# A change to a kernel

A Trainium2 kernel in Tile. Each change is traced through the code before it is run; then its result is given, and at the end why.

## The inputs

From the reference program:

~~~python
D_MODEL = 1024
BATCH = 1
SEQ = 1024
DEPTH = 2
DEC_BATCH = 8
DEC_SEQ = 1
PAST_LEN = 4096
PAGE_SIZE = 128
N_A = DEPTH // 2
N_B = DEPTH - N_A
D_A = D_MODEL
DK_A = 128
H_A = D_A // DK_A
DV_A = D_A // H_A
CHUNK_A = 32
LB_FLOOR = 1e-30
H_B = D_MODEL // 128
NOPE = 128
ROPE_DIM = 64
V_DIM = 128
Q_LORA = 384
KV_LORA = 256
ROPE_THETA = 10000.0
Q_BLOCK = 128
SCALE = (NOPE + ROPE_DIM) ** -0.5
MASK_VALUE = -1e30
D_FF = ((8 * D_MODEL // 3 + 255) // 256) * 256
EPS = 1e-6
kernel_name = 'yoco_hgrn2_mla_decoder_step'
_drawn_inputs = setup_inputs
def setup_inputs(seed: int = 0) -> dict:
    key = jax.random.key(seed)
    ks = jax.random.split(key, 24)
    f32 = jnp.float32
    def nrm(k, shape, fan_in):
        return jax.random.normal(k, shape, f32) * (fan_in ** -0.5)
    def gain(k, shape):
        return 1.0 + 0.05 * jax.random.normal(k, shape, f32)
    n_pages = PAST_LEN // PAGE_SIZE
    n_used = DEC_BATCH * n_pages
    n_pool = n_used + max(1, n_used // 4)
    page_table = jax.random.permutation(ks[5], n_pool)[:n_used].reshape(DEC_BATCH, n_pages).astype(jnp.int32)
    return {
        'x_prompt': jax.random.normal(ks[0], (BATCH, SEQ, D_MODEL), f32),
        'x_sample': jax.random.normal(ks[1], (DEC_BATCH, DEC_SEQ, D_MODEL), f32),
        'state_hgrn': 0.3 * jax.random.normal(ks[2], (N_A, DEC_BATCH, H_A, DK_A, DV_A), f32),
        'cache_kv_latent': jax.random.normal(ks[3], (n_pool, PAGE_SIZE, KV_LORA), f32),
        'cache_k_rope': jax.random.normal(ks[4], (n_pool, PAGE_SIZE, ROPE_DIM), f32),
        'page_table': page_table,
        'norm_gains': gain(ks[6], (DEPTH, 4, D_MODEL)),
        'w_ffn_in': nrm(ks[7], (DEPTH, D_MODEL, 2 * D_FF), D_MODEL),
        'w_ffn_out': nrm(ks[8], (DEPTH, D_FF, D_MODEL), D_FF),
        'w_in_a': nrm(ks[9], (N_A, D_MODEL, 4 * D_A), D_MODEL),
        'lb_logits': 0.5 * jax.random.normal(ks[10], (N_A, D_A), f32),
        'g_norm_a': gain(ks[11], (N_A, D_A)),
        'w_out_a': nrm(ks[12], (N_A, D_A, D_MODEL), D_A),
        'kv_norm': gain(ks[13], (D_MODEL,)),
        'w_dkv': nrm(ks[14], (D_MODEL, KV_LORA + ROPE_DIM), D_MODEL),
        'kv_a_norm': gain(ks[15], (KV_LORA,)),
        'w_ukv': nrm(ks[16], (KV_LORA, H_B * (NOPE + V_DIM)), KV_LORA),
        'w_dq': nrm(ks[17], (N_B, D_MODEL, Q_LORA), D_MODEL),
        'q_a_norm': gain(ks[18], (N_B, Q_LORA)),
        'w_uq': nrm(ks[19], (N_B, Q_LORA, H_B * (NOPE + ROPE_DIM)), Q_LORA),
        'w_out_b': nrm(ks[20], (N_B, H_B * V_DIM, D_MODEL), H_B * V_DIM),
    }
def setup_inputs(seed=0):
    import zlib
    import numpy as np
    out = dict(_drawn_inputs(seed))
    spreads = {}
    factors = {}
    for name, (base, spread) in spreads.items():
        noise = np.random.default_rng([zlib.crc32(name.encode()), seed]).standard_normal(out[name].shape)
        drawn = base * np.exp(spread * noise) if base else spread * noise
        out[name] = jnp.asarray(drawn.astype(out[name].dtype))
    for name, factor in factors.items():
        out[name] = (out[name] * factor).astype(out[name].dtype)
    return out
~~~

## The kernel

This version passes the check below. Parts that the changes do not touch are left out, as marked.

~~~python
import itertools
from contextlib import ExitStack
import concourse.bass as bass
import concourse.tile as tile
from concourse import mybir
from concourse._compat import with_exitstack
F32 = mybir.dt.float32
F32R = mybir.dt.float32r
BF16 = mybir.dt.bfloat16
U8 = mybir.dt.uint8
I32 = mybir.dt.int32
AF = mybir.ActivationFunctionType
ALU = mybir.AluOpType
AX = mybir.AxisListType
P = 128
D = 1024
KC = D // P
SEQ = 1024
NB = 8
# ... lines 20 to 25 stand in the diff
EPS = 1e-6
LAT = 256
ROPE = 64
QL = 384
NPG = 32
PAGE = 128
SCALE = (128 + 64) ** -0.5
class Core:
    def __init__(self, ctx, tc, c):
        self.tc, self.nc, self.ctx = tc, tc.nc, ctx
        nc = self.nc
        tc.keep_in_program_order(nc.scalar.preload_act_table_set("natural_log_exp_and_others"))
        self.const = ctx.enter_context(tc.tile_pool(name="const", bufs=1))
        self.rp = ctx.enter_context(tc.tile_pool(name="rp", bufs=1))
        self.ps = ctx.enter_context(tc.tile_pool(name="ps", bufs=8, space=bass.MemoryType.PSUM))
        self.wp = ctx.enter_context(tc.tile_pool(name="wp", bufs=3))
        self.ident = self.const.tile([P, P], F32, name="ident")
        nc.sync.dma_start(out=self.ident, in_=c["ident"])
        self.one = self.const.tile([P, P], F32, name="one")
        nc.vector.memset(self.one, 1.0)
        self.one32 = self.const.tile([P, P], F32, name="one32")
        nc.vector.memset(self.one32, 1.0 / 32)
        self.eps = self.const.tile([P, 1], F32, name="eps")
        nc.vector.memset(self.eps, EPS)
        self.xpool = None
        self.early, self.ahead = [], {}
        self.accs = None
        self.pre = None
        self.open_x()
    def open_x(self):
        self.xh, self.xl = [None] * NS, [None] * NS
        self.xpool = self.right("xpool")
# ... lines 58 to 72 left out
    def right(self, name, bufs=1):
        st = ExitStack()
        return st, st.enter_context(self.tc.tile_pool(name=name, bufs=bufs, side="right", reuse_waits="tile"))
    def x_tiles(self, pool, spans):
        for s in spans:
            self.xh[s] = pool.tile([P, KC, W], F32R, name=f"xh{s}")
            self.xl[s] = pool.tile([P, KC, W], F32R, name=f"xl{s}")
# ... lines 80 to 84 left out
    def new_acc(self):
        return self.accs[1].tile([P, KC, W], F32, name="acc", tag="acc")
    def psum(self):
        return self.ps.tile([P, 512], F32, name="ps", tag="ps")
    def load_gains(self, rows, among):
# ... lines 90 to 92 left out
        cols = self.const.tile([P, n], F32, name="gains")
# ... lines 94 to 98 left out
        def turn():
            pt = self.psum()
            nc.tensor.transpose(pt[:, :n], nat[:n, :], self.ident[:n, :n])
            nc.vector.tensor_copy(cols, pt[:, :n])
        self.turn_gains = turn
        return cols
    def split(self, hi, lo, src, lo_eng=None):
        self.nc.scalar.copy(hi, src)
        (lo_eng or self.nc.vector).tensor_tensor(out=lo, in0=src, in1=hi, op=ALU.subtract)
    def weight(self, src, a, b, gain=None, pool=None, nb=2, place=None, eng=None):
        if self.early:
            return self.early.pop(0)
        nc = self.nc
        n = a * b
        raw = self.wp.tile([P, 1024], F32, name="raw", tag="raw", bufs=2)
        if place:
            wh, wl = place
        else:
            nb = 3 if pool is None else nb
            pool = pool or self.wp
            w = pool.tile([P, 2, 1024], F32R, name="w", tag="w", bufs=nb)
            wh, wl = w[:, 0], w[:, 1]
        rv = raw[:, :n].rearrange("p (a b) -> p a b", a=a)
        for dst, sp in (src if isinstance(src, list) else [(slice(0, b), src)]):
            nc.sync.dma_start(out=rv[:, :, dst], in_=sp)
        if gain is not None:
            nc.gpsimd.tensor_tensor(out=rv, in0=rv, in1=gain.unsqueeze(2).to_broadcast([P, a, b]), op=ALU.mult)
        nc.scalar.copy(wh[:, :n], raw[:, :n])
        eng = eng or (nc.vector if gain is not None else nc.gpsimd)
        for o in range(0, n, 512):
            sl = slice(o, min(o + 512, n))
            eng.tensor_tensor(out=wl[:, sl], in0=raw[:, sl], in1=wh[:, sl], op=ALU.subtract)
        return (wh[:, :n].rearrange("p (a b) -> p a b", a=a), wl[:, :n].rearrange("p (a b) -> p a b", a=a))
# ... lines 132 to 150 stand in the diff
        if (n, s) in self.ahead:
            return self.ahead.pop((n, s))
        pp = self.psum()[:, :W]
        self.mm3(pp, [((wt[0][:, j, :], wt[1][:, j, :]), self.xterm(j, s)) for j in range(KC)])
        return pp
    def rstd(self, pool, srcs, ones, n, out=None, tags=("rs_m", "rs_y", "rs_q"), exp=False):
        nc = self.nc
        pv = self.psum()[:, :W]
        for i, t in enumerate(srcs):
            nc.tensor.matmul(pv, lhsT=ones, rhs=t, start=i == 0, stop=i == len(srcs) - 1)
        m, y, q = (pool.tile([P, W], F32, name=i, tag=i) for i in tags)
        nc.scalar.activation(out=m, in_=pv, func=AF.Identity, scale=1.0 / n, bias=self.eps)
        if exp:
            nc.scalar.activation(out=y, in_=m, func=AF.Ln)
            nc.scalar.activation(out=y, in_=y, func=AF.Exp, scale=-0.5)
        else:
            nc.scalar.activation(out=y, in_=pv, func=AF.Abs_reciprocal_sqrt, scale=1.0 / n, bias=self.eps)
        nc.scalar.activation(out=q, in_=y, func=AF.Square)
        nc.vector.scalar_tensor_tensor(out=q, in0=q, scalar=-0.5, in1=m, op0=ALU.mult, op1=ALU.mult)
        out = y if out is None else out
        nc.vector.scalar_tensor_tensor(out=out, in0=q, scalar=1.5, in1=y, op0=ALU.add, op1=ALU.mult)
        yield
        return out
    def put_x(self, s, c, y, gain):
        nc = self.nc
        xh, xl = self.xh[s][:, c, :], self.xl[s][:, c, :]
        if gain is None:
            nc.scalar.copy(xh, y)
            nc.vector.tensor_tensor(out=xl, in0=y, in1=xh, op=ALU.subtract)
        else:
            nc.scalar.activation(out=xh, in_=y, func=AF.Copy, scale=gain[:, c:c + 1])
            nc.vector.scalar_tensor_tensor(out=xl, in0=y, scalar=gain[:, c:c + 1], in1=xh, op0=ALU.mult, op1=ALU.subtract)
    def new_r(self, s):
        return self.rp.tile([P, W], F32, name=f"r{s}", tag=f"r{s}")
class Squares:
    def __init__(self, k, pool, tag="sq", bufs=5, rev=0):
        self.rev = rev
        self.k, self.pool, self.tag, self.bufs, self.ready, self.n = k, pool, tag, bufs, [], 0
    def add(self, src, eng=None, place=None):
# ... lines 190 to 196 left out
    def flush(self):
        k = self.k
        while len(self.ready) >= 4:
            if self.n == 0:
                self.ps = k.psum()
            for i in (range(4), (3, 2, 1, 0), (3, 0, 1, 2), (1, 0, 3, 2))[self.rev]:
                k.nc.tensor.matmul(self.ps[32 * i:32 * i + 32, :W], lhsT=k.one[:, :32], rhs=self.ready[i], start=self.n == 0, stop=self.n == KC - 4, tile_position=(0, 32 * i))
            self.n += 4
            self.ready = self.ready[4:]
    def rstd(self, out=None, tags=("rs_m", "rs_y", "rs_q"), exp=False):
        self.flush()
        yield
        t = self.pool.tile([P, W], F32, name=tags[0], tag=tags[0])
        self.k.nc.scalar.copy(t, self.ps[:, :W])
        yield
        return (yield from self.k.rstd(self.pool, [t], self.k.one32, D, out, tags, exp))
def result(gen):
    while True:
        try:
            next(gen)
        except StopIteration as e:
            return e.value
KN = {
    'hgrn': {'first': (3, 1, 2, 3), 'lags': (1, 1), 'fp': 4, 'fs': 4, 'rev1': 0, 'rev2': 0, 'rate': 2, 'rate0': 0},
    'ffn0': {'first': (1, 1, 3, 4), 'lags': (1, 0), 'fp': 5, 'fs': 4, 'rev1': 0, 'rev2': 0, 'rate': 2, 'rate0': 0},
    'mla': {'first': (2, 1, 1, 4), 'lags': (1, 1), 'fp': 3, 'fs': 6, 'rev1': 3, 'rev2': 3, 'rate': 2, 'rate0': 0},
    'fills': (2, 3, 4, 5, 7, 8, 10, 11, 12, 13),
    'early': (8, 1),
    'ev': (0, 0, 1),
    'm1': 2,
    'm2': 3,
    'm3': 4,
    'hm': 2,
    'ho': 1,
    'groups': ((0, 4), (4, 7), (7, 8)),
    'brate': 2,
    'pace': (8, 26, 13),
    'ahead': 3,
# ... lines 235 to 241 stand in the diff
    def products(s):
        sq = Squares(k, pool, rev=kn['rev1'])
        for c in range(KC):
            outf(s, c)
            sq.add(acc[s][:, c:c + 1, :])
            if c == kn['fp']:
                sq.flush()
            yield sq
    def norm(s, sq):
        last = s == NS - 1
        for _ in range(lags[0]):
            yield
        r1 = yield from sq.rstd()
        s2 = Squares(k, pool, rev=kn['rev2'])
# ... lines 256 to 267 stand in the diff
            elif c < 2:
                ss.append(k.rp.tile([P, W], F32, name=f"ss{c}", tag=f"ss{c}"))
                nc.scalar.activation(out=ss[c], in_=y, func=AF.Square)
            else:
                nc.scalar.activation(out=xs, in_=y, func=AF.Square)
# ... lines 273 to 282 stand in the diff
    def catch_up(n):
        while behind and n:
            if next(behind[0], behind) is behind:
                behind.pop(0)
            n -= 1
    for s in range(NS):
# ... lines 289 to 297 stand in the diff
    catch_up(-1)
    return rs
EV = KN['ev']
def load_x(k, x_prompt, x_sample, g_next, x_d, tile_x, tile_y, pool):
    nc = k.nc
    tiles = [(t, o, min(P, W - o)) for t, o in enumerate(range(0, W, P))]
    xs, ys = {}, {}
    def fetch(s):
        xs[s] = []
        for t, o, n in tiles:
            t0 = s * W + o
            m = min(n, SEQ - t0)
            if s == 0:
                xt = k.x0[t]
            else:
                xt = tile_x()
                nc.sync.dma_start(out=xt[:m, :], in_=x_prompt[0, t0:t0 + m, :])
            if m < n:
                nc.sync.dma_start(out=xt[m:n, :], in_=x_sample[:, 0, :])
            xs[s].append(xt)
    def turn(s):
        y = ys[s] = tile_y()
        for t, o, n in tiles:
            for hf in range(2):
                pt = k.psum()
                for j in range(4):
                    c = 4 * hf + j
                    nc.tensor.transpose(pt[:, j * n:(j + 1) * n], xs[s][t][:n, c * P:(c + 1) * P], k.ident[:n, :n])
                pv = pt[:, :4 * n].rearrange("p (j n) -> p j n", j=4)
                (nc.scalar.copy if hf and EV[s] else nc.vector.tensor_copy)(y[:, 4 * hf:4 * hf + 4, o:o + n], pv)
# ... lines 328 to 368 left out
def finish_out(k, pool, outf, acc, g_post, x_d, y_prompt, y_sample):
    nc = k.nc
    tiles = [(t, o, min(P, W - o)) for t, o in enumerate(range(0, W, P))]
# ... lines 372 to 374 left out
    places = ("xh0", "xl0", "xh1")
    ys, sums, turned = {}, {}, {}
    def turn(s, c):
        i = next(i for i, (lo, hi) in enumerate(groups) if lo <= c < hi)
        lo, hi = groups[i]
# ... lines 380 to 383 left out
        for t, o, n in tiles:
# ... lines 385 to 387 left out
            if c == hi - 1:
                src, cols = turned[t][:n, :(hi - lo) * P], slice(lo * P, hi * P)
# ... lines 390 to 392 left out
    def close(s, xs):
# ... lines 394 to 398 left out
        nc.scalar.activation(out=y, in_=v, func=AF.Abs_reciprocal_sqrt, scale=1.0 / D, bias=k.eps)
        nc.vector.tensor_tensor(out=q, in0=y, in1=y, op=ALU.mult)
        nc.vector.scalar_tensor_tensor(out=q, in0=q, scalar=-0.5, in1=m, op0=ALU.mult, op1=ALU.mult)
        nc.vector.scalar_tensor_tensor(out=y, in0=q, scalar=1.5, in1=y, op0=ALU.add, op1=ALU.mult)
        for t, o, n in tiles:
            yt = ys[s][t][:n]
            for hf in range(2):
                yield
                pt = k.psum()
                for j in range(4):
                    nc.tensor.transpose(pt[:n, j * P:(j + 1) * P], xs[:, 4 * hf + j, o:o + n], k.ident)
                cols = slice(512 * hf, 512 * hf + 512)
                nc.vector.scalar_tensor_tensor(out=yt[:, cols], in0=yt[:, cols], scalar=y[:n, t:t + 1], in1=pt[:n, :], op0=ALU.mult, op1=ALU.add)
# ... lines 412 to 417 left out
    for s in range(NS):
        for c in range(KC):
            outf(s, c)
            if c == 0:
                xs = k.xpool[1].tile([P, KC, W], F32, name="xs", tag=places[s])
                nc.sync.dma_start(out=xs, in_=x_d[s])
            for _ in range(KN['brate'] if c and behind is not None else 0):
                next(behind, None)
            if c:
                turn(s, c - 1)
        for _ in behind or ():
            pass
# ... lines 430 to 489 stand in the diff
def out_chunk(k, wt, G, fs, s, dc):
    po = k.psum()[:, :W]
    ds = slice(dc * P, (dc + 1) * P)
    k.mm3(po, [((wt[f][0][:, 0, ds], wt[f][1][:, 0, ds]), G[f, s]) for f in fs])
    return po
class OutProj:
    def __init__(self, k, w_out, o_dram):
        self.k, self.w_out, self.o_dram, self.wt = k, w_out, o_dram, {}
        self.low, self.acc, self.kept = None, None, None
    def weight(self, f, pool=None, place=None):
        self.wt[f] = self.k.weight(self.w_out[f * P:(f + 1) * P, :].unsqueeze(1), 1, D, None, pool, H - 3 if self.low is None else 1, place, self.k.nc.vector if pool is not None else None)
    def load(self, s, hs):
        k = self.k
        for i, x in enumerate((k.xh, k.xl)):
            k.nc.sync.dma_start(out=x[s][:, hs, :].bitcast(F32), in_=self.o_dram[hs, i, :, s * W:(s + 1) * W].rearrange("h p t -> p h t"))
    def part(self, f, dc):
        return tuple(w[:, 0, dc * P:(dc + 1) * P] for w in self.wt[f])
    def first(self, n, heads=H - 1):
        k = self.k
        self.partial, self.loaded = n, heads
        self.load(0, slice(0, heads))
        k.xpool2[0].close()
        self.kept, pool = k.right("kept")
        self.sums = [pool.tile([P, KC, W], F32, name="sums")]
        yield from self.add_up(0, n, lambda f: k.xterm(f, 0))
    def first2(self, n):
        k = self.k
        self.partial = self.loaded = n
        self.sums = self.acc[:2]
        st, pool = k.right("o")
# ... lines 520 to 526 left out
    def add_up(self, s, n, term):
        k = self.k
        for dc in range(KC):
            po = k.psum()[:, :W]
# ... lines 531 to 533 left out
    def run(self, end):
        k, nc = self.k, self.k.nc
        with ExitStack() as st:
# ... lines 537 to 540 left out
            op = st.enter_context(k.tc.tile_pool(name="op", bufs=1, reuse_waits="tile"))
            acc, f0, done = self.acc, self.partial, self.loaded
# ... lines 543 to 545 left out
            if len(self.sums) == 1:
                parts = ((1, slice(0, done)), (0, slice(done, H)), (1, slice(done, H)))
            else:
                parts = ((0, slice(done, H)), (1, slice(done, H)))
            for s, hs in parts:
                self.load(s, hs)
            po = [k.psum()[:, :W] for dc in range(KC)]
# ... lines 553 to 555 left out
            def outf(s, dc):
                to = acc[s][:, dc, :]
# ... lines 558 to 572 left out
class HgrnGates:
    def __init__(self, k, lbl):
        nc = k.nc
        n = H
        t = lambda name: k.const.tile([P, n], F32, name=name)
        p, e, rs, lbm, self.oml, self.dlb, self.roml, self.nlb = (t(f"lb{i}") for i in range(8))
        nc.vector.tensor_tensor(out=e, in0=lbl, in1=lbl, op=ALU.subtract)
        nc.scalar.activation(out=e, in_=e, func=AF.Exp)
        nc.vector.reciprocal(rs, e)
        nc.vector.tensor_tensor(out=p, in0=e, in1=rs, op=ALU.mult)
        nc.vector.tensor_tensor(out=e, in0=p, in1=p, op=ALU.subtract)
        nc.vector.tensor_scalar(out=lbm, in0=e, scalar1=1e-30, scalar2=None, op0=ALU.max)
        nc.vector.tensor_tensor(out=self.dlb, in0=e, in1=lbm, op=ALU.subtract)
        nc.vector.tensor_scalar(out=self.oml, in0=e, scalar1=-1.0, scalar2=1.0, op0=ALU.mult, op1=ALU.add)
        nc.vector.tensor_scalar(out=lbm, in0=lbm, scalar1=float(2.0 ** 50), scalar2=None, op0=ALU.mult)
        nc.scalar.activation(out=lbm, in_=lbm, func=AF.Ln)
        nc.vector.reciprocal(self.roml, self.oml)
        self.loglb = t("loglb")
        nc.vector.tensor_scalar(out=self.loglb, in0=lbm, scalar1=-50.0 * 0.6931471805599453, scalar2=None, op0=ALU.add)
        nc.vector.tensor_scalar(out=self.nlb, in0=self.loglb, scalar1=-1.0, scalar2=None, op0=ALU.mult)
def hgrn_first(w_in):
    w_in = w_in.rearrange("(c p) f -> p c f", p=P)
    return [(w_in[:, :, t * D:t * D + P], KC, P) for t in (1, 0)]
SMALL = (16, 8, 4, 2, 1, 0)
def hgrn(k, c, w_in, gnorm, lbl, state, load, st_p, st_s, o_dram, v_dram, out):
    nc, tc = k.nc, k.tc
    w_in = w_in.rearrange("(c p) f -> p c f", p=P)
    CH = 4
    HW_ = CH * P
    HT = T // 2
    out.low = ExitStack()
    bp, ip, vp, gp, lp = (out.low.enter_context(tc.tile_pool(name=n, bufs=m, reuse_waits="tile")) for n, m in (("bp", 2), ("ip", 1), ("vp", 2), ("big", 1), ("lp", 2)))
    with ExitStack() as st:
        tp = st.enter_context(tc.tile_pool(name="tp", bufs=1, reuse_waits="tile"))
        hp = st.enter_context(tc.tile_pool(name="hp", bufs=2, reuse_waits="tile"))
# ... lines 608 to 613 left out
        xs = iter([(vp, "vn"), (vp, "vn"), (ip, "lin_i"), (bp, "b"), (bp, "b"), (vp, "vn")])
        ys = itertools.cycle([lambda: gp.tile([P, KC, W], F32, name="y0", tag="big"), lambda: lp.tile([P, KC, W], F32, name="y0", tag="lin")])
        loads = load(lambda: (lambda pool, tag: pool.tile([P, D], F32, name="xt", tag=tag))(*next(xs)), lambda: next(ys)(), tp)
# ... lines 617 to 624 left out
        def proj(h):
# ... lines 626 to 632 left out
            for n, name in enumerate("fqig"):
# ... lines 634 to 664 left out
                if name == "f":
                    for hf in range(2):
                        x = f[:, hf * HT:(hf + 1) * HT]
                        tw = ip.tile([P, T], F32, name="tw", tag="lin_i")
                        t1, t2 = tw[:, :HT], tw[:, HT:]
# ... lines 670 to 678 left out
                    fs = hp.tile([P, NB], F32, name="fs")
# ... lines 680 to 723 left out
                x = tp.tile([P, HW_], F32, name="X", bufs=4)
# ... lines 725 to 784 left out
                kn = tp.tile([P, HW_], F32, name="kn")
# ... lines 786 to 794 left out
                    Sn = tp.tile([P, P], F32, name="S", bufs=8)
# ... lines 796 to 842 left out
                    sq = tp.tile([P, HW_], F32, name="X", bufs=4)[:, :W]
# ... lines 844 to 920 left out
        out.weight(3, None, (b_tile(), ip.tile([P, 1024], F32R, name="w", tag="lin_i")))
        fill = out.first(4)
        for i, _ in enumerate(recs[H - 1][0]):
            if i % KN['hm'] == KN['ho']:
                next(fill, None)
        for _ in fill:
# ... lines 927 to 931 left out
        out.acc = [lp.tile([P, KC, W], F32, name="acc", tag="lin") for s in range(NS)]
# ... lines 933 to 938 left out
def mla_first(a, g_kv):
    w_dkv = a["w_dkv"].rearrange("(c p) f -> p c f", p=P)
    return [(w_dkv[:, :, j * P:(j + 1) * P], KC, P, g_kv) for j in range(2)]
def mla(k, c, a, o, g_in, g_kv, g_c, g_q, r, x_done, o_dram, later, fill):
    nc, tc = k.nc, k.tc
    w_ukv = a["w_ukv"].rearrange("(c p) f -> p c f", p=P)
    with ExitStack() as st:
        mp = st.enter_context(tc.tile_pool(name="mp", bufs=1, reuse_waits="tile"))
# ... lines 947 to 955 left out
        with tc.tile_pool(name="qp", bufs=1, reuse_waits="tile") as qp:
# ... lines 957 to 966 left out
            with tc.tile_pool(name="ep", bufs=1, reuse_waits="tile") as ep:
# ... lines 968 to 971 left out
def mla_in(k, c, a, o, g_in, g_kv, g_c, r, ch, cl, krs, krl, qah, qal, rcos, rsin, cns, krn, cnat):
# ... lines 973 to 975 left out
    with ExitStack() as st:
        ip = st.enter_context(tc.tile_pool(name="ip", bufs=1, reuse_waits="tile"))
# ... lines 978 to 982 left out
        def proj(src, gain, dst, n=None):
# ... lines 984 to 1046 left out
        def run(gens, n):
            for g in gens:
                next(g)
                for _ in range(n):
                    if side and next(side[0], side) is side:
                        side.pop(0)
# ... lines 1053 to 1059 left out
        last = queries(NS - 1)
# ... lines 1061 to 1072 left out
        for _ in g:
            pass
def mla_prompt(k, ep, c, a, w_ukv, g_q, ch, cl, krs, krl, qah, qal, rcos, rsin, qns, qrn, o_dram, pages, first):
# ... lines 1076 to 1079 left out
    with ExitStack() as st:
        vp = st.enter_context(tc.tile_pool(name="vp", bufs=3, reuse_waits="tile"))
        ap = st.enter_context(tc.tile_pool(name="ap", bufs=2, reuse_waits="tile"))
# ... lines 1083 to 1182 left out
            rs = ap.tile([P, 1], F32, name="rs", bufs=4)
# ... lines 1184 to 1239 left out
        for _ in prep(0):
# ... lines 1241 to 1255 left out
        for _ in att:
            next(fill, None)
        for _ in fill:
            pass
class Pinned:
    def __init__(self, tc, eng):
        self.tc, self.eng = tc, eng
# ... lines 1263 to 1265 left out
    def __init__(self, k, a, c, pool):
        nc = k.nc
        self.k, self.cn, self.rn, self.dma = k, {}, {}, k.nc.gpsimd
        self.cache_c = a["cache_kv_latent"].rearrange("n (r u) x -> (n r) (u x)", u=8)
        self.cache_r = a["cache_k_rope"].rearrange("n (r u) x -> (n r) (u x)", u=8)
        self.c, self.table = c, a["page_table"].rearrange("b (q g) -> g (b q)", g=8)
        self.idx = pool.tile([P, NB * NPG // 8], I32, name="idx")
# ... lines 1273 to 1287 left out
        at = bass.IndirectOffsetOnAxis(ap=self.idx[:, n:n + 1], axis=0)
# ... lines 1289 to 1300 left out
    pool, tag, bufs = where
    return pool.tile(shape, F32, name=name, tag=tag, bufs=bufs)
def turn(DVE, cn, rn, t):
    to = t.rearrange("p n u i -> p u n i")
# ... lines 1305 to 1319 left out
M = 32
# ... lines 1321 to 1325 left out
def sample_first(k, w_ukv, pages, old, ep, pool, qns, QS):
    nc = k.nc
    raw, w = (k.wp, "raw", 2), (k.wp, "w", 3)
# ... lines 1329 to 1344 left out
        for _ in range(EARLY[1] if h >= EARLY[0] else 0):
# ... lines 1346 to 1354 left out
def mla_sample(k, c, w_ukv, pages, old, pick, SA, cns, krn, cnat, qrn, QS, o_dram, later, fill):
    nc, tc = k.nc, k.tc
    NE, TB = 2, 4
    with ExitStack() as st:
        sp = st.enter_context(tc.tile_pool(name="sp", bufs=1, reuse_waits="tile"))
# ... lines 1360 to 1362 left out
        cp = turning.enter_context(tc.tile_pool(name="cp", bufs=1, reuse_waits="tile"))
        more = [(cp, f"c{i}", 1) for i in range(6)]
# ... lines 1365 to 1380 left out
        todo, last = [], {}
# ... lines 1382 to 1391 left out
        def load(now):
            while todo and todo[0][0] <= now:
                _, n, gather, where = todo.pop(0)
                gather(n, where)
# ... lines 1396 to 1399 left out
        def queries():
            qrb = qrn.rearrange("p h b -> p b h")
            for i in range(4):
                rows = slice(M * i, M * i + M)
                for f in range(4):
                    fs = slice(M * f, M * f + M)
                    (nc.scalar.copy if f % 2 else DVE.tensor_copy)(QB[rows, :, f:8:4, i, :].rearrange("p b j h -> p j b h"), QS[fs, :, :, :])
                for f in range(2):
                    fs = slice(M * f, M * f + M)
# ... lines 1409 to 1419 left out
        def scores(b):
            sc, raw = k.psum(), []
# ... lines 1422 to 1463 left out
        def latent(b):
            E = lambda m: ES[b % NE][:, m * H:m * H + M]
            po = k.psum()
# ... lines 1467 to 1480 left out
            to = olT[:, :, :, b]
# ... lines 1482 to 1485 left out
        for _ in pages.rest:
            pass
        idle = iter(())
        S, C, L = ({b: f(b) if 0 <= b < NB else idle for b in range(-2, NB + 2)} for f in (scores, softmax, latent))
        for b in range(NB + 2):
# ... lines 1491 to 1502 left out
            for i in range(8):
# ... lines 1504 to 1509 left out
                load(8 * b + i)
                if (b, i) == (NB, 1):
                    turning.close()
                if (b - NB, i) in FILLS:
                    next(fill, None)
        wr = up_half(k, w_ukv, 1, [place([P, 1024], "wu", (old, t, 1)) for t in ("rcos", "rsin")])
# ... lines 1516 to 1519 left out
        osh, osl = (k.rp.tile([P, H * NB], F32R, name="os", tag=t) for t in ("ss0", "ss1"))
        k.split(osh, osl, pf[:, :H * NB])
        for i, t in ((0, osh), (1, osl)):
            nc.sync.dma_start(out=o_dram[:, i, :, SEQ:T].rearrange("h p b -> p h b"), in_=t.bitcast(F32).rearrange("p (h b) -> p h b", h=H))
        for _ in fill:
            pass
@with_exitstack
def tile_yoco_step(ctx, tc, a, c, o, phases=("hgrn", "ffn0", "mla", "ffn1")):
    k = Core(ctx, tc, c)
    nc = tc.nc
    rows = [
        a["norm_gains"].rearrange("l i (c p) -> (l i c) p", p=P),
        a["kv_norm"].rearrange("(c p) -> c p", p=P),
        a["kv_a_norm"].rearrange("(c p) -> c p", p=P),
        a["q_a_norm"].rearrange("l (c p) -> (l c) p", p=P),
        a["lb_logits"].rearrange("l (c p) -> (l c) p", p=P),
        a["g_norm_a"].rearrange("l (c p) -> (l c) p", p=P),
    ]
    cols = k.load_gains(rows, k.first_x(a["x_prompt"]))
    gain = lambda l, i: cols[:, (l * 4 + i) * 8:(l * 4 + i) * 8 + 8]
    lbl, gnorm = cols[:, 77:85], cols[:, 85:93]
# ... lines 1541 to 1557 stand in the diff
        nxt = phases[n + 1] if n + 1 < len(phases) else None
# ... lines 1559 to 1571 stand in the diff
            out = OutProj(k, a["w_out_a"][0], od)
            hgrn(k, c, a["w_in_a"][0], gnorm, lbl, a["state_hgrn"], load, o["state_hgrn_prompt"], o["state_hgrn_sample"], od, vd, out)
            r = out.run(end)
        elif ph == "mla":
            od = dram.tile([H, 2, P, T], F32, name="od_b")
            out = OutProj(k, a["w_out_b"][0], od)
            def first():
                k.accs = ()
                k.open_x()
                out.acc = [k.new_acc() for s in range(NS)]
                yield from out.first2(3)
# ... lines 1583 to 1589 stand in the diff
    t = np.arange(P)
    u = np.arange(32)
    lev = np.zeros((P, 6, 32), np.float32)
    for n, h in enumerate(SMALL):
        if h:
            m = (u[:, None] // (2 * h) == u[None, :] // (2 * h)) & (u[:, None] // h < u[None, :] // h)
        else:
            m = np.eye(32)
        lev[:, n, :] = np.tile(m, (4, 1))
    half = ROPE // 2
    inv = (10000.0 ** (-np.arange(half) / half)).astype(np.float32)
# ... lines 1601 to 1611 left out
_INS = [
    "x_prompt", "x_sample", "state_hgrn", "cache_kv_latent", "cache_k_rope", "page_table",
    "norm_gains", "w_ffn_in", "w_ffn_out", "w_in_a", "lb_logits", "g_norm_a", "w_out_a",
    "kv_norm", "w_dkv", "kv_a_norm", "w_ukv", "w_dq", "q_a_norm", "w_uq", "w_out_b",
]
_OUTS = {
    "y_prompt": (1, SEQ, D),
    "y_sample": (NB, 1, D),
# ... lines 1620 to 1634 left out
        return nc.dram_tensor(name, a.shape, mybir.dt.from_np(a.dtype), kind="ExternalInput").ap()
# ... lines 1636 to 1639 left out
        for i, (n, shape) in enumerate(_OUTS.items())
# ... lines 1641 to 1645 left out
~~~

## The check

Each version is built for the chip and then run in the instruction-level simulator with its race detector on. The run must end, and the outputs must be finite and agree with the reference within bounds. A version can fail by a data race, a semaphore race, a deadlock, NaN or inf, wrong values, a read of memory that it has not written, or a refusal by the build. The simulator fills memory that was never written with NaN and refuses most reads of bytes that still belong to an earlier tile. Tile gives a tile its slot at its first write; tiles of one tag take their slots in the order in which the code first writes them, while other ready work may be reordered; a deadlock over slots is found when the kernel is built.

## Change 1, to the kernel above

~~~diff
--- before.py
+++ after.py
@@ -20,6 +20,7 @@
 T = SEQ + NB
 NS = 3
 W = T // NS
+Q = W // 2
 FF = 2816
 NF = FF // P
 H = 8
@@ -132,19 +133,20 @@
     def prefetch(self, reqs, pool=None):
         self.early = [self.weight(*q, None, pool) if len(q) == 3 else self.weight(*q) for q in reqs]
     def open_pre(self):
-        self.pre, pool = self.right("pre", 2)
-        return pool
+        self.pre = self.right("pre", 2)
+        return self.pre[1]
     def close_pre(self):
         if self.pre is not None:
-            self.pre.close()
+            self.pre[0].close()
             self.pre = None
-    def mm3(self, out, terms, first=True, last=True):
+    def mm3(self, out, terms, first=True, last=True, more=False):
         nc = self.nc
         n = len(terms)
+        skip = {"skip_group_check": True} if more else {}
         for i, ((wh, wl), (ah, al)) in enumerate(terms):
-            nc.tensor.matmul(out, lhsT=wh, rhs=ah, start=first and i == 0, stop=False)
-            nc.tensor.matmul(out, lhsT=wh, rhs=al, start=False, stop=False)
-            nc.tensor.matmul(out, lhsT=wl, rhs=ah, start=False, stop=last and i == n - 1)
+            nc.tensor.matmul(out, lhsT=wh, rhs=ah, start=first and i == 0, stop=False, **skip)
+            nc.tensor.matmul(out, lhsT=wh, rhs=al, start=False, stop=False, **skip)
+            nc.tensor.matmul(out, lhsT=wl, rhs=ah, start=False, stop=last and i == n - 1, **skip)
     def xterm(self, k, s):
         return (self.xh[s][:, k, :], self.xl[s][:, k, :])
     def xproduct(self, wt, s, n=None):
@@ -235,7 +237,7 @@
     'pvl': 2,
     'pre': 0,
 }
-def finish(k, pool, outf, acc, g_post, g_next, x_d, prefetch, at, kn):
+def finish(k, pool, outf, acc, g_post, g_next, x_d, prefetch, at, kn, gated=None):
     first, lags = kn['first'], kn['lags']
     nc = k.nc
     rs = [None] * NS
@@ -256,12 +258,13 @@
         ss = []
         for c in range(KC):
             y = acc[s][:, c, :]
-            xs = pool.tile([P, W], F32, name="xs", tag="xs", bufs=6)
+            xs = pool.tile([P, W], F32, name="xs", tag="xs", bufs=4 if gated else 6)
             nc.sync.dma_start(out=xs, in_=x_d[s][:, c, :])
             nc.vector.scalar_tensor_tensor(out=y, in0=y, scalar=g_post[:, c:c + 1], in1=r1, op0=ALU.mult, op1=ALU.mult)
             (nc.vector if last and c % 3 == 2 else nc.gpsimd).tensor_tensor(out=y, in0=y, in1=xs, op=ALU.add)
-            k.put_x(s, c, y, g_next)
-            if not last:
+            if not gated:
+                k.put_x(s, c, y, g_next)
+            if not last or gated:
                 s2.add(acc[s][:, c:c + 1, :], None, xs)
                 if c == kn['fs']:
                     s2.flush()
@@ -273,10 +276,15 @@
                 (nc.vector if c % 2 else nc.gpsimd).tensor_tensor(out=ss[c % 2], in0=ss[c % 2], in1=xs, op=ALU.add)
             yield
         nc.scalar.dma_start(out=x_d[s], in_=acc[s])
-        if not last:
+        if not last or gated:
             for _ in range(lags[1]):
                 yield
-            rs[s] = yield from s2.rstd(k.new_r(s))
+            r = rs[s] = yield from s2.rstd(k.new_r(s))
+            for c in range(KC if gated else 0):
+                xs = pool.tile([P, W], F32, name="xs", tag="xs", bufs=4)
+                nc.vector.scalar_tensor_tensor(out=xs, in0=acc[s][:, c, :], scalar=g_next[:, c:c + 1], in1=r, op0=ALU.mult, op1=ALU.mult)
+                k.split(k.xh[s][:, c, :], k.xl[s][:, c, :], xs, nc.gpsimd if last and c % 2 else None)
+                yield
         else:
             rs[s] = lambda pool, tags: result(k.rstd(pool, ss, k.one, D, k.new_r(s), tags))
     behind = []
@@ -289,9 +297,12 @@
         for i, sq in enumerate(products(s)):
             if s == at and i == 0:
                 prefetch()
-            catch_up(kn['rate'] if i else kn['rate0'])
+            catch_up(3 if gated else kn['rate'] if i else kn['rate0'])
         behind.append(norm(s, sq))
-    for i, m in enumerate(first):
+    if gated:
+        for _ in gated.before():
+            catch_up(3)
+    for i, m in enumerate(() if gated else first):
         n, s = divmod(i, NS - 1)
         catch_up(m)
         k.ahead[n, s] = k.xproduct(k.early[n], s)
@@ -430,60 +441,203 @@
         behind = close(s, xs)
     for _ in behind:
         pass
-LAST = 3
-def ffn_first(w_in):
-    w_in = w_in.rearrange("(c p) f -> p c f", p=P)
-    return [(w_in[:, :, :P], KC, P), (w_in[:, :, FF:FF + P], KC, P)]
-def ffn(k, w_in, w_out, r, end):
+LAST, GROUP = 3, 2
+PLAIN, AHEAD = 4, 2
+PRODUCTS = (("A11", "B11"), ("S1", "T1"), ("S2", "T2"), ("S4", "B22"), ("S3", "T3"), ("A12", "B21"), ("A22", "T4"))
+NP_ = len(PRODUCTS)
+KH = KC // 2
+class Gated:
+    def __init__(self, k, w_in, g_d):
+        self.k, self.w_in, self.g_d = k, w_in.rearrange("(c p) f -> p c f", p=P), g_d
+        self.parts, self.half, self.X, self.plain_w = {}, None, {}, {}
+        self.making = itertools.chain(*(self.make(f) for f in range(PLAIN, NF)))
+        self.made = 0
+    def columns(self, f, i):
+        return self.w_in[:, :, i * FF + f * P:i * FF + (f + 1) * P]
+    def plain_weights(self, f):
+        if f < PLAIN and f not in self.plain_w:
+            place = None
+            if f == 0:
+                ts = [self.k.pre[1].tile([P, 2, T if i else 1024], F32R, name="w", tag=f"w{i}", bufs=1) for i in range(2)]
+            self.plain_w[f] = [self.k.weight(self.columns(f, i), KC, P, place=(ts[i][:, 0, :1024], ts[i][:, 1, :1024]) if f == 0 else None) for i in range(2)]
+    def new_gs(self):
+        return self.k.pre[1].tile([P, 2, W], F32R, name="gs", tag="gs", bufs=2)
+    def store(self, f, s, gs):
+        self.k.nc.scalar.dma_start(out=self.g_d[f, :, :, s * W:(s + 1) * W], in_=gs.bitcast(F32))
+    def plain(self, f, s):
+        k, nc = self.k, self.k.nc
+        wg, wu = self.plain_w[f]
+        pg = k.xproduct(wg, s)
+        a = k.rp.tile([P, W], F32, name="a", tag=f"ss{(f * NS + s) % 2}")
+        nc.scalar.activation(out=a, in_=pg, func=AF.Silu)
+        yield
+        pu = k.xproduct(wu, s)
+        nc.vector.tensor_tensor(out=a, in0=pu, in1=a, op=ALU.mult)
+        gs = self.new_gs()
+        k.split(gs[:, 0], gs[:, 1], a)
+        self.store(f, s, gs)
+        yield
+    def before(self):
+        for f in range(AHEAD):
+            self.plain_weights(f)
+            for s in range(NS - 1):
+                yield from self.plain(f, s)
+    def ahead(self, n):
+        while self.made < n and next(self.making, False) is not False:
+            self.made += 1
+    def slot(self):
+        if self.half is None:
+            t = self.k.wp.tile([P, 2, 1024], F32R, name="w", tag="w", bufs=3)
+            self.half = t[:, 1]
+            return t[:, 0]
+        h, self.half = self.half, None
+        return h
+    def make(self, f):
+        k, nc = self.k, self.k.nc
+        A = []
+        for i in range(2):
+            raw = k.wp.tile([P, 1024], F32, name="raw", tag="raw", bufs=2)
+            nc.sync.dma_start(out=raw.rearrange("p (a b) -> p a b", a=KC), in_=self.columns(f, i))
+            A += [raw[:, :512], raw[:, 512:]]
+        src = dict(zip(("A11", "A12", "A21", "A22"), A))
+        how = {"S1": ("A21", "A22", ALU.add), "S2": ("S1", "A11", ALU.subtract), "S4": ("A12", "S2", ALU.subtract), "S3": ("A11", "A21", ALU.subtract)}
+        for name, _ in PRODUCTS:
+            if name in how:
+                a, b, op = how[name]
+                src[name] = self.pool.tile([P, 512], F32, name="S", bufs=2)
+                nc.gpsimd.tensor_tensor(out=src[name], in0=src[a], in1=src[b], op=op)
+            w = self.slot()
+            hi, lo = w[:, :512], w[:, 512:1024]
+            k.split(hi, lo, src[name])
+            self.parts[f, name] = [t.rearrange("p (a b) -> p a b", a=KH) for t in (hi, lo)]
+            yield True
+    def tokens(self, s, places):
+        k, nc = self.k, self.k.nc
+        view = lambda i, j: [x[s][:, i * KH:(i + 1) * KH, j * Q:(j + 1) * Q] for x in (k.xh, k.xl)]
+        B11, B12, B21, B22 = (view(i, j) for i in range(2) for j in range(2))
+        for name, B in zip(("B11", "B21", "B22"), (B11, B21, B22)):
+            self.X[s, name] = B
+        t, d = (self.pool.tile([P, KH, Q], F32, name=i) for i in "td")
+        minus = lambda eng, out, a, b: eng.tensor_tensor(out=out, in0=a, in1=b, op=ALU.subtract)
+        plus = lambda out, a, b: nc.vector.tensor_tensor(out=out, in0=a, in1=b, op=ALU.add)
+        for name, a, b in (("T3", B22, B12), ("T1", B12, B11), ("T2", B22, None), ("T4", B21, None)):
+            if b:
+                minus(nc.gpsimd, d, a[1], b[1])
+                minus(nc.vector, t, a[0], b[0])
+                yield
+                plus(t, t, d)
+            else:
+                minus(nc.vector, t, a[0], t)
+                yield
+                plus(t, t, a[1])
+            yield
+            X = self.X[s, name] = places.pop(0)
+            k.split(X[0], X[1], t)
+            yield
+    def visit(self, f):
+        k, nc = self.k, self.k.nc
+        A, C, t1, t2, t5, gs = {}, {}, {}, {}, {}, {}
+        temp = lambda name, s: self.pool.tile([P, Q], F32, name=f"{name}{s}")
+        for name, xname in PRODUCTS:
+            wh, wl = self.parts.pop((f, name))
+            for s in range(NS):
+                xh, xl = self.X[s, xname]
+                if name == "A11":
+                    A[s] = k.psum()[:, :Q]
+                elif name in ("S1", "A12"):
+                    C[s] = k.psum()[:, :Q]
+                to = C[s] if name in ("S1", "S4", "A12") else A[s]
+                more = name not in ("A11", "S1", "A12")
+                k.mm3(to, [((wh[:, j, :], wl[:, j, :]), (xh[:, j, :], xl[:, j, :])) for j in range(KH)], not more, True, more)
+                if name == "A11":
+                    t1[s] = temp("t1", s)
+                    nc.scalar.copy(t1[s], to)
+                elif name == "S1":
+                    t5[s] = temp("t5", s)
+                    nc.scalar.copy(t5[s], to)
+                elif name == "S2":
+                    t2[s] = temp("t2", s)
+                    nc.scalar.copy(t2[s], to)
+                elif name == "S4":
+                    nc.vector.tensor_tensor(out=t2[s], in0=to, in1=t2[s], op=ALU.add)
+                    nc.scalar.activation(out=t2[s], in_=t2[s], func=AF.Silu)
+                elif name == "S3":
+                    nc.vector.tensor_tensor(out=t5[s], in0=to, in1=t5[s], op=ALU.add)
+                    nc.vector.tensor_tensor(out=t5[s], in0=t5[s], in1=t2[s], op=ALU.mult)
+                    gs[s] = self.new_gs() if s == 2 else self.pool.tile([P, 2, W], F32R, name="gs", tag="td"[s])
+                    k.split(gs[s][:, 0, Q:], gs[s][:, 1, Q:], t5[s])
+                elif name == "A12":
+                    nc.vector.tensor_tensor(out=t1[s], in0=to, in1=t1[s], op=ALU.add)
+                    nc.scalar.activation(out=t1[s], in_=t1[s], func=AF.Silu)
+                else:
+                    nc.vector.tensor_tensor(out=t1[s], in0=to, in1=t1[s], op=ALU.mult)
+                    k.split(gs[s][:, 0, :Q], gs[s][:, 1, :Q], t1[s])
+                    self.store(f, s, gs[s])
+            yield
+    def run(self, then):
+        k = self.k
+        with k.tc.tile_pool(name="fa", bufs=1, reuse_waits="tile") as self.pool:
+            accs = [k.new_acc() for i in range(2)] if k.accs else []
+            room = [t.bitcast(F32R).rearrange("p c w -> p (c w)")[:, i * 2 * KH * Q:(i + 1) * 2 * KH * Q].rearrange("p (i c w) -> p i c w", i=2, c=KH) for t in accs for i in range(2)]
+            places = [self.pool.tile([P, 2, KH, Q], F32R, name=f"X{i}") for i in range(4 * NS - len(room))] + room
+            places = [(t[:, 0], t[:, 1]) for t in places]
+            forming = itertools.chain(*(self.tokens(s, places) for s in range(NS)))
+            plain = [(f, NS - 1) for f in range(AHEAD)] + [(f, s) for f in range(AHEAD, PLAIN) for s in range(NS)]
+            for n, (f, s) in enumerate(plain):
+                self.plain_weights(min(f + (s < NS - 1) if f < AHEAD else f, PLAIN - 1))
+                for _ in self.plain(f, s):
+                    for _ in range(3):
+                        next(forming, None)
+                if s == NS - 2:
+                    self.plain_weights(f + 1)
+                if n == len(plain) - 1:
+                    self.ahead(1)
+            for _ in forming:
+                pass
+            for f in range(PLAIN, NF):
+                if f == NF - 1:
+                    then()
+                for i, _ in enumerate(PRODUCTS):
+                    if i == 0:
+                        steps = self.visit(f)
+                    self.ahead((f - PLAIN) * NP_ + i + 5)
+                    next(steps)
+def ffn(k, gated, w_out, g_d, end):
     nc, tc = k.nc, k.tc
-    w_in = w_in.rearrange("(c p) f -> p c f", p=P)
+    G, wo = {}, {}
+    def fetch(f, new, pool=None):
+        if (f, 0) not in G:
+            t = new([P, 2, T])
+            nc.sync.dma_start(out=t.bitcast(F32), in_=g_d[f])
+            for s in range(NS):
+                G[f, s] = tuple(t[:, i, s * W:(s + 1) * W] for i in range(2))
+        if f not in wo:
+            wo[f] = k.weight(w_out[f * P:(f + 1) * P, :].unsqueeze(1), 1, D, None, pool)
+    def then():
+        fetch(0, lambda shape: k.pre[1].tile(shape, F32R, name="w", tag="w1", bufs=1))
+    gated.run(then)
     with ExitStack() as st:
         accp = st.enter_context(tc.tile_pool(name="accp", bufs=1, reuse_waits="tile"))
+        gp = st.enter_context(tc.tile_pool(name="gp", bufs=2, reuse_waits="tile"))
         acc = [k.new_acc() if k.accs is not None and s < NS - 1 else accp.tile([P, KC, W], F32, name=f"acc{s}") for s in range(NS)]
-        gp = st.enter_context(tc.tile_pool(name="gp", bufs=2, reuse_waits="tile"))
-        G = {}
-        wo = {}
-        def inp(f):
-            wg = k.weight(w_in[:, :, f * P:(f + 1) * P], KC, P)
-            wu = k.weight(w_in[:, :, FF + f * P:FF + (f + 1) * P], KC, P)
+        f = 0
+        while f < NF - LAST:
+            fs = range(f, min(f + (GROUP if f else 1), NF - LAST))
             for s in range(NS):
-                if callable(r[s]):
-                    r[s] = r[s](gp, ("u", "a", "u"))
-                pg = k.xproduct(wg, s, 0)
-                a = gp.tile([P, W], F32, name="a")
-                nc.vector.tensor_tensor(out=a, in0=pg, in1=r[s], op=ALU.mult)
-                nc.scalar.activation(out=a, in_=a, func=AF.Silu)
-                pu = k.xproduct(wu, s, 1)
-                u = gp.tile([P, W], F32, name="u")
-                nc.vector.tensor_tensor(out=u, in0=pu, in1=r[s], op=ALU.mult)
-                nc.gpsimd.tensor_tensor(out=u, in0=u, in1=a, op=ALU.mult)
-                gh = gp.tile([P, W], F32R, name="gh", bufs=NS * LAST + 1)
-                gl = gp.tile([P, W], F32R, name="gl", bufs=NS * LAST + 1)
-                k.split(gh, gl, u)
-                G[f, s] = (gh, gl)
-                if s == 0:
-                    wo[f] = k.weight(w_out[f * P:(f + 1) * P, :].unsqueeze(1), 1, D, None, gp if f < NF - 1 else None)
-                yield
-        units = [inp(f) for f in range(NF)]
-        for f, n in ((0, NS - 1), (1, NS - 1), (0, 1)):
-            for _ in range(n):
-                next(units[f])
-        for f in range(1, NF):
-            if f < NF - 1:
-                for _ in units[f]:
-                    pass
+                for dc in range(KC):
+                    n = fs[-1] + 1 + s
+                    if dc == 0 and s < 2 and n < NF:
+                        fetch(n, lambda shape: gp.tile(shape, F32R, name="G", bufs=4), gp if n % 2 else None)
+                    po = out_chunk(k, wo, G, fs, s, dc)
+                    if f == 0:
+                        nc.scalar.copy(acc[s][:, dc, :], po)
+                    else:
+                        nc.vector.tensor_tensor(out=acc[s][:, dc, :], in0=po, in1=acc[s][:, dc, :], op=ALU.add)
+            f = fs[-1] + 1
             k.close_pre()
-            if f <= NF - LAST:
-                for s in range(NS):
-                    for dc in range(KC):
-                        po = out_chunk(k, wo, G, [f - 1], s, dc)
-                        if f == 1:
-                            nc.scalar.copy(acc[s][:, dc, :], po)
-                        else:
-                            nc.vector.tensor_tensor(out=acc[s][:, dc, :], in0=po, in1=acc[s][:, dc, :], op=ALU.add)
+        for f in range(NF - LAST, NF):
+            fetch(f, lambda shape: gp.tile(shape, F32R, name="G", bufs=4), gp if f % 2 else None)
         def outf(s, dc):
-            if dc == 0:
-                next(units[NF - 1])
             po = out_chunk(k, wo, G, range(NF - LAST, NF), s, dc)
             nc.vector.tensor_tensor(out=acc[s][:, dc, :], in0=po, in1=acc[s][:, dc, :], op=ALU.add)
         return end(st, outf, acc)
@@ -1541,17 +1695,11 @@
     dram = ctx.enter_context(tc.tile_pool(name="dram", bufs=1, space=bass.MemoryType.DRAM))
     x_d = dram.tile([NS, P, KC, W], F32, name="x_d")
     pre = {"hgrn": gain(0, 0), "ffn0": gain(0, 2), "mla": None, "ffn1": gain(1, 2)}
-    firsts = {
-        "hgrn": lambda: hgrn_first(a["w_in_a"][0]),
-        "ffn0": lambda: ffn_first(a["w_ffn_in"][0]),
-        "mla": lambda: mla_first(a, cols[:, 64:72]),
-        "ffn1": lambda: ffn_first(a["w_ffn_in"][1]),
-    }
+    firsts = {"hgrn": lambda: hgrn_first(a["w_in_a"][0]), "mla": lambda: mla_first(a, cols[:, 64:72])}
+    g_d = dram.tile([NF, P, 2, T], F32, name="g_d")
+    gated = {f"ffn{l}": Gated(k, a["w_ffn_in"][l], g_d) for l in range(2)}
     k.prefetch(firsts[phases[0]]())
     load = lambda *tiles: load_x(k, a["x_prompt"], a["x_sample"], pre[phases[0]], x_d, *tiles)
-    if phases[0] != "hgrn":
-        with tc.tile_pool(name="ld", bufs=2, reuse_waits="tile") as lp:
-            r = [g() for g in load(lambda: lp.tile([P, D], F32, name="xt"), lambda: lp.tile([P, KC, W], F32, name="y0"), lp)]
     for n, ph in enumerate(phases):
         l = 0 if ph in ("hgrn", "ffn0") else 1
         gi = 0 if ph in ("hgrn", "mla") else 2
@@ -1559,13 +1707,15 @@
         def end(st, outf, acc):
             prefetch, at = None, 1
             if ph in ("hgrn", "mla") and nxt is not None:
-                prefetch = lambda: k.prefetch(firsts[nxt](), k.open_pre())
+                def prefetch():
+                    k.open_pre()
+                    gated[nxt].plain_weights(0)
             elif nxt is not None:
                 prefetch, at = lambda: k.prefetch(firsts[nxt]()), NS - 1
             fp = st.enter_context(tc.tile_pool(name="fin", bufs=1, reuse_waits="tile"))
             if nxt is None:
                 return finish_out(k, fp, outf, acc, a["norm_gains"][l, gi + 1], x_d, o["y_prompt"], o["y_sample"])
-            return finish(k, fp, outf, acc, gain(l, gi + 1), pre[nxt], x_d, prefetch, at, KN[ph])
+            return finish(k, fp, outf, acc, gain(l, gi + 1), pre[nxt], x_d, prefetch, at, KN[ph], gated.get(nxt))
         if ph == "hgrn":
             od = dram.tile([H, 2, P, T], F32, name="od_a")
             vd = dram.tile([H, NB, P], F32, name="vd")
@@ -1583,7 +1733,7 @@
             mla(k, c, a, o, gain(1, 0), cols[:, 64:72], cols[:, 72:74], cols[:, 74:77], r, k.close_x, od, lambda: [out.weight(f) for f in range(3)], first())
             r = out.run(end)
         else:
-            r = ffn(k, a["w_ffn_in"][l], a["w_ffn_out"][l], r, end)
+            r = ffn(k, gated[ph], a["w_ffn_out"][l], g_d, end)
     k.close_x()
 def constants():
     import numpy as np
~~~

### Trace

1. Hunks in order.
- `Q = W // 2`: T=1032, W=344, Q=172, NF=22, KH=4.
- `open_pre` keeps (stack, pool) in `k.pre`; `mm3` gains `more` (`skip_group_check`).
- `finish` with `gated`: `xs` bufs 4, normalised split into `xh/xl`, `gated.before()` replaces `first`.
- `Gated`: chunks 0–3 plain, 4–21 by seven Winograd products; tags `w0`, `w1`, `gs` (pre), `raw`, `w` (wp), `ss0/1` (rp), pool `fa`, `acc` tiles as room, PSUM `ps`, DRAM `g_d`.
- `ffn`: reloads `g_d` into `G` (bufs 4), output weights from wp or gp.
- Driver: `g_d` [22,128,2,1032], new prefetch.

2. Is the algebra right? With P1..P7 in `PRODUCTS` order A11·B11, S1·T1, S2·T2, S4·B22, S3·T3, A12·B21, A22·T4: bank A holds P1, then P1+P6, then +S3T3, then +A22·T4.
- t2 = P1+P6; at S4, C = S1T1+S4B22, sum is C12, then Silu.
- t5 = S1T1 + (P1+P6+S3T3) = C22.
- t1 = P1 + A12B21 = C11.
- C21 needs −A22(T2−B21). `tokens` gives T2 = B22−T1 (t still holds T1) and T4 = B21−T2, so the sign is right.
- A11/A12 are `raw[:, :512]`, `raw[:, 512:]` of the gate columns; C11·C21 goes to `:Q`, C12·C22 to `Q:`. The algebra closes.

3. Does the S1 `start=True` clear bank A's bits? A[s] and C[s] are separate `k.psum()` tiles, each padded to a bank. The Trainium skill, PSUM page, says a first matmul clears bits only in its own bank, and allows a synchronised read of a partial sum. Live banks: three A, three C, plus new C tiles at A12, whose predecessors were last read at S4. At most 8 slots are needed, and old C frees without later work.

4. `S` has bufs=2 and order S1, S2, S4, S3. S4 takes S1's slot; S1's readers are its split and S2, both earlier. S3 takes S2's slot; its readers are the split and S4. No op writes the slot it reads.

5. `raw` bufs=2 in `make`: both raw tiles of f+1 wait on the last readers of f (A12 split, A22 split). Those need `w` slots, checked next.

6. Does `ahead` exhaust tag `w` (bufs 3, two parts per tile)? Part n sits in tile n//2. Before product step n, `ahead(n+5)` makes parts 0..n+4.
- n=0: tiles 0,1,2, three live.
- n=1: part 5, tile 2.
- n=2: part 6 opens tile 3, needing tile 0 (parts 0,1), consumed in steps 0,1.
- Even n: tile n/2+2 needs parts n−2, n−1, already issued.
- `ahead(1)` after the last plain trip takes the slot of wg2 (plain order wg1, wu1, wg2, wu2, wg3, wu3), all read.
- End: 126 parts, 63 tiles, `half` ends None. `then()` at f=21 (119 steps issued, 123 parts made, tiles 0..61) allocates wo0, needing tile 59 (parts 118, 119). Part 119 is consumed by step 119, which follows in code but needs only its own part and X. Tile 62 (part 124, made before step 120) now needs tile 60, holding parts 120 and 121.
- Steps 120, 121 read parts made already, on TensorE; their evacuations `nc.scalar.copy(t5[s], to)` and `nc.scalar.copy(t2[s], to)` follow the blocked `split` in ScalarE code order. Other ready work may be reordered, and the tag order binds only `w`. Tile 60 is released by matmuls alone: step 120 needs new C banks (3 A + 3 C ≤ 8), step 121 accumulates on A after the t1 copies of step 119. No cycle forms.
- wo0's `raw` waits for raw of make(21), freed by part 124 (A12 split), which needs tile 62 as above; but wo0's `w` tile must be written before tile 62, since tiles of one tag are first written in code order. wo0's first write is `nc.scalar.copy(wh[:, :n], raw[:, :n])`, which needs its raw.

7. Following that through. Tag `raw`, bufs 2: make(21) covers parts 119..125. Its two raw tiles are allocated when part 119 is made, which is at `ahead(120)`, n=115, before `then()`.
- raw_gate(21) holds A11, A12; last reader is the split of A12, part 119+5=124.
- raw_up(21) holds A21, A22; last reader is the split of A22, part 125.
- Before `then()`, the last call is f=20, i=6: `ahead(16*7+6+5)` = 123 parts, 0..122. Part 122 opened tile 61; part 123 takes its second half.
- `then()` → `fetch(0)` → `k.weight(..., None, pool=None)`: `raw` tile from wp, third live, and `w` tile from wp tag `w`, `nb = 3`.
- That raw cannot get a slot until part 124 or part 125 has been split.
- Parts 124 and 125 both write tile 62, `self.slot()` at `ahead(125)`, which is allocated and written in code after wo0's `w` tile under the same tag.
- Tile 62's first write must follow wo0's first write; wo0's first write needs its raw DMA; that DMA needs a raw slot released by a write into tile 62. The cycle is closed, whatever else is reordered.

8. Count check: is `k.early` non-empty, short-cutting `weight`? For ffn phases prefetch now calls `plain_weights(0)`, not `k.prefetch`; the next `k.prefetch` is in ffn0's `end`, later. `if f not in wo` is true for f=0. So `weight` allocates both tiles. Even apart from the `w` order, only a release of make(21)'s raw frees a slot, and both releases lie in tile 62.

9. Other places, briefly.
- `gs` in `visit`: s=0,1 reuse tags "t","d" of `fa` (2752 B each, same as [4,172] fp32), after forming ends. s=2 uses pre `gs`, one per visit.
- `G[0]` on tag `w1` [P,2,T] follows wu0, fully read at plain (0,2). `g_d[0]` is stored for all three spans by then.
- Output loop: f=0 fetches 1,2; group 1–2 fetches 3,4; four G live with bufs 4. wo tiles: odd from gp (2), even from wp; wo3 and wo1 live together fit.
- `xs` bufs 4 against `Squares.add(place=xs)`: the body of `add` is left out.
- `room`: each acc tile has 2752 elements, two places of 2·4·172=1376. Space beside `fa` cannot be totalled from the printed lines.

10. Weighing. The algebra, PSUM groups and DRAM order close. The slot cycle of step 7 (wo0's raw → split of part 124/125 → tile 62 → wo0's `w` first write → wo0's raw) rests on printed lines and holds on every schedule; it would be found at build in ffn0. An earlier refusal for space or for `skip_group_check` is possible but not shown. The forecast is a deadlock over slots.

Verdict before the run: it deadlocks (chance of passing: 17 in 100).

### Result

The version deadlocked.

~~~text
DeadlockException: Deadlock detected!
Tile raw_15554 (needed by I-15556, InstDMACopy from kernel.py::124) is waiting for a slot of tag 'raw' (without tag= or offset=, a tile's tag is its name) of pool 'wp' (bufs=2); all of that tag's slots are held by raw_15346, raw_15348.
If the tiles on a line above must be live at the same time, raise bufs= for their tag or give some of them another tag.
  line 1792, in kernel: with tile.TileContext(nc, schedule_with_timeline_sim=True) as tc:
~~~

## Trying a fix

Step 7 found it: `raw_15554` is likely wo0's load, and `raw_15346` and `raw_15348` the pair of `make(21)`, filling `bufs=2`. `then()` in `run` sets it off. A repair must write wo0 after parts 124 and 125; moving the call keeps both tags' sizes.

~~~diff
--- before.py
+++ after.py
@@ -596,10 +596,10 @@
                 pass
             for f in range(PLAIN, NF):
-                if f == NF - 1:
-                    then()
                 for i, _ in enumerate(PRODUCTS):
                     if i == 0:
                         steps = self.visit(f)
                     self.ahead((f - PLAIN) * NP_ + i + 5)
+                    if f == NF - 1 and i == 3:
+                        then()
                     next(steps)
 def ffn(k, gated, w_out, g_d, end):
~~~

At f=21, `ahead` reaches all 126 parts at i=2, so at i=3 both last splits precede `then()`. The `w` tile of wo0 takes tile 60's slot, whose parts 120 and 121 are already consumed; tile 62 no longer waits behind it. No tile is added. The output loop, the second gated phase and the numerical bounds remain unproved, since the build stopped here. Passing is more likely than not. Chance of passing: 66 in 100.

The patched version passed the check.

The run confirms in the simulator, not on a chip, that the moved call cures the fault. "A repair must write wo0 after parts 124 and 125" is too strong: by the printed lines a third `raw` slot would also open the cycle, though that was not run and its space was not tried. In the code `fetch(0)` now stands three product steps later, its `g_d` load included, though all 126 parts already exist at i=2.

## Why change 1 failed

The rule that decides is Tile's, stated with the check: tiles of one tag are first written in code order, so the last parts' `w` tile waits for that of `wo[0]`. Before the change, `weight` took a raw and read it out inside the same call. The new `make` holds two raws across its yields, so a call placed between two yields, before the split of A12, finds both slots held.

On a chip. The build stops while the instructions are being ordered, so no program exists and nothing reaches a chip.

The trace in hindsight. Step 7 decided it, and its counts recompute.

Step 6 is false at "No cycle forms": the tile of part 124 must also follow the first write of `wo[0]`, as step 7 then found. Step 6 also names the wrong tile for `ahead(1)`: with three slots and the order wg1, wu1, wg2, wu2, wg3, wu3, the next tile has to wait for wu2, not only wg2. Both are read by then, so nothing hangs on it. Step 2 mislabels a product: in `PRODUCTS` order S2·T2 is P3, so bank A and t2 hold P1+P3, not P1+P6; the algebra still closes.

The patched version settles the doubts on space, `skip_group_check` and `xs` bufs 4, by its build and its run in the simulator only. The last of these rests on the left-out body of `Squares.add`.

To carry over. When a load placed between the steps of other work takes slots from two shared tags, count which earlier tiles still hold the first tag. Where they fill it, check that a slot is freed by readers that neither write nor wait for a tile of the second tag that the code first writes after the load's own.
